# A change to a kernel

A Trainium2 kernel in Tile. Each change is traced through the code before it is run; then its result is given, and at the end why.

## The inputs

From the reference program:

~~~python
D_MODEL = 1024
BATCH = 1
SEQ = 2048
DEPTH = 1
CTX_LEN = 256
GRID_W = 64
RET_HEADS = 4
RET_DK = 128
RET_DV = 128
RET_CHUNK = 128
RET_W = RET_HEADS * RET_DV
RET_SCALE = RET_DK ** -0.5
ATT_HEADS = 8
ATT_KV_HEADS = 2
ATT_GROUP = ATT_HEADS // ATT_KV_HEADS
ATT_HD = 64
ATT_W = ATT_HEADS * ATT_HD
ATT_SCALE = ATT_HD ** -0.5
Q_BLOCK = 128
MIX_W = RET_W + ATT_W
D_FF = 4 * D_MODEL
ROPE_BASE = 10000.0
EPS = 1e-6
RQ_OFF = 0
RK_OFF = RQ_OFF + RET_HEADS * RET_DK
RV_OFF = RK_OFF + RET_HEADS * RET_DK
RG_OFF = RV_OFF + RET_W
AQ_OFF = RG_OFF + RET_W
AK_OFF = AQ_OFF + ATT_W
AV_OFF = AK_OFF + ATT_KV_HEADS * ATT_HD
D_IN = AV_OFF + ATT_KV_HEADS * ATT_HD
SPLIT_IDX = [RK_OFF, RV_OFF, RG_OFF, AQ_OFF, AK_OFF, AV_OFF]
kernel_name = "hybrid_retention_gqa_dit_layer"
_drawn_inputs = setup_inputs
def setup_inputs(seed: int = 0) -> dict:
    key = jax.random.key(seed)
    ks = jax.random.split(key, 17)
    f32 = jnp.float32
    nrm = lambda k, shape, s: jax.random.normal(k, shape, f32) * s
    base_rate = -(5.0 + jnp.arange(RET_HEADS, dtype=f32)) * np.float32(np.log(2.0))
    return {
        "x": nrm(ks[0], (BATCH, SEQ, D_MODEL), 1.0),
        "c": nrm(ks[1], (BATCH, D_MODEL), 1.0),
        "ctx": nrm(ks[2], (BATCH, CTX_LEN, D_MODEL), 1.0),
        "c_ctx": nrm(ks[3], (D_MODEL,), 1.0),
        "w_mod": nrm(ks[4], (DEPTH, D_MODEL, 6 * D_MODEL), 0.01),
        "b_mod": nrm(ks[5], (DEPTH, 6 * D_MODEL), 0.02),
        "norm1_g": 1.0 + nrm(ks[6], (DEPTH, D_MODEL), 0.02),
        "norm2_g": 1.0 + nrm(ks[7], (DEPTH, D_MODEL), 0.02),
        "w_in": nrm(ks[8], (DEPTH, D_MODEL, D_IN), D_MODEL ** -0.5),
        "w_out": nrm(ks[9], (DEPTH, MIX_W, D_MODEL), MIX_W ** -0.5),
        "ret_log_rate": base_rate[None, None, :] + nrm(ks[10], (DEPTH, 2, RET_HEADS), 0.05),
        "ret_gn_g": 1.0 + nrm(ks[11], (DEPTH, RET_W), 0.02),
        "q_norm_g": 1.0 + nrm(ks[12], (DEPTH, ATT_HD), 0.02),
        "k_norm_g": 1.0 + nrm(ks[13], (DEPTH, ATT_HD), 0.02),
        "w_ff1": nrm(ks[14], (DEPTH, D_MODEL, D_FF), D_MODEL ** -0.5),
        "w_ff2": nrm(ks[15], (DEPTH, D_FF, D_MODEL), D_FF ** -0.5),
        "final_norm_g": 1.0 + nrm(ks[16], (D_MODEL,), 0.02),
    }
def setup_inputs(seed=0):
    import zlib
    import numpy as np
    out = dict(_drawn_inputs(seed))
    spreads = {}
    factors = {'ctx': 4.538,
     'c_ctx': 7.475,
     'norm1_g': 8.0,
     'norm2_g': 8.0,
     'ret_gn_g': 8.0,
     'q_norm_g': 8.0,
     'k_norm_g': 8.0,
     'final_norm_g': 2.86}
    for name, (base, spread) in spreads.items():
        noise = np.random.default_rng([zlib.crc32(name.encode()), seed]).standard_normal(out[name].shape)
        drawn = base * np.exp(spread * noise) if base else spread * noise
        out[name] = jnp.asarray(drawn.astype(out[name].dtype))
    for name, factor in factors.items():
        out[name] = (out[name] * factor).astype(out[name].dtype)
    return out
~~~

## The kernel

This version passes the check below. Parts that the changes do not touch are left out, as marked.

~~~python
import math
from contextlib import ExitStack
import numpy as np
import concourse.bass as bass
import concourse.tile as tile
from concourse import mybir
from concourse._compat import with_exitstack
from concourse.masks import make_identity
F32 = mybir.dt.float32
F32R = mybir.dt.float32r
F16 = mybir.dt.float16
BF16 = mybir.dt.bfloat16
# ... lines 13 to 16 left out
PSUM = bass.MemoryType.PSUM
DRAM = bass.MemoryType.DRAM
P = 128
D = 1024
KT = D // P
SEQ = 2048
CTX = 256
NT = SEQ // P
NC = CTX // P
NK = NT + NC
H = 4
CH = 128
HD = 64
DFF = 4096
# ... lines 31 to 37 stand in the diff
C_RQ, C_RK, C_RV, C_RG, C_AQ, C_AKV = 0, 512, 1024, 1536, 2048, 2560
def f32(ap):
    return ap.bitcast(F32)
def bc(ap, shape):
    return ap.to_broadcast(shape)
@with_exitstack
def layer_kernel(ctx: ExitStack, tc: tile.TileContext, a: dict, out: bass.AP):
    nc = tc.nc
    mm = nc.tensor.matmul
    const = ctx.enter_context(tc.tile_pool(name="const", bufs=1, reuse_waits="tile"))
    dram = ctx.enter_context(tc.tile_pool(name="dram", bufs=1, space=DRAM))
# ... lines 49 to 65 left out
    rk_d = scratch("rk", NK, [P, 512])
    rv_d = scratch("rv", NK, [P, 512])
    rg_d = scratch("rg", NT, [P, 512])
    aq_d = scratch("aq", NT, [P, 2, 4, P], F16)
    qt_d = scratch("qt", NT, [P, 512])
    kt_d = scratch("kt", NT, [P, 512])
    av_d = dram.tile([P, 2, NK, HD], F32, name="av", tag="av")
    sf_d = scratch("sf", NT, [P, 512])
    wo_d = dram.tile([P, KT, 2, D], F16, name="wod", tag="wod")
    h2_d = scratch("h2", NT, [P, KT, P])
    x1_d = scratch("x1", NT, [P, D])
    hf_d = [scratch(f"hf{i}", 7, [P, 2, 4, 512], F16) for i in range(2)]
    w2f_d = [scratch(f"w2f{s}", 7, [P, 2, 2, 512], F16) for s in range(8)]
    w2g_d = scratch("w2g", 7, [P, 2, 2, 512], F16)
    gs_d = dram.tile([D], F32, name="gs", tag="gs")
    gate_d = [dram.tile([D], F32, name=f"gate{r}", tag=f"gate{r}") for r in range(2)]
    a1 = const.tile([P, 2, KT], F32, name="a1")
    s1 = const.tile([P, 2, KT], F32, name="s1")
    a2 = const.tile([P, KT], F32, name="a2")
    s2 = const.tile([P, KT], F32, name="s2")
# ... lines 86 to 89 left out
    scw = const.tile([P, 1], F32, name="scw")
    scv = const.tile([P, 1], F32, name="scv")
    gns = const.tile([P, 2], F32, name="gns")
    sco = const.tile([P, 1], F32, name="sco")
    def binade(x):
        nc.vector.tensor_scalar_max(x, x, 1e-15)
        nc.vector.tensor_single_scalar(x.bitcast(I32), x.bitcast(I32), 0x7F800000, op=ALU.bitwise_and)
    keep = ctx.enter_context(ExitStack())
    kp = keep.enter_context(tc.tile_pool(name="kp", bufs=1, reuse_waits="tile"))
    ks = kp.tile([P, 2, NK * P], F16, name="ks")
    wv = kp.tile([P, 2, NK, 2 * VL], F16, name="wv")
    inv = kp.tile([P, 1], F32, name="inv")
    dT, tf, tb = (kp.tile([P, 4, P], F32, name=n) for n in ("dT", "tf", "tb"))
    kd = kp.tile([P, 2, 4], F32, name="kd")
    cd = kp.tile([P, 2, 4], F32, name="cd")
    class Group:
# ... lines 106 to 121 stand in the diff
            if r < 8:
                k = ks[:, self.g, r % 4 * 512 : (r % 4 + 1) * 512]
                mm(m, self.qr[:, 0, h + r // 4], k, start=True, stop=True)
            else:
                for e in range(2):
                    k = ks[:, self.g, 2048:]
                    mm(m[:, 256 * e : 256 * e + 256], self.qr[:, 0, h + e], k, start=True, stop=True)
        def maximum(self, i):
            h, r = i // 9, i % 9
            m = self.m.pop(i)
            if r < 8:
                src, dst = m, self.nm[:, h, r // 4, r % 4 : r % 4 + 1]
            else:
                src, dst = m.rearrange("p (e k) -> p e k", e=2), self.nm[:, h, :, 4]
            nc.vector.tensor_reduce(dst, src, axis=AX.X, op=ALU.max, negate=True)
        def least(self, mt):
            self.mt = mt
# ... lines 139 to 146 stand in the diff
            nc.scalar.activation(self.qr[64:, 1], self.m[64:], AF.Copy, scale=1 / ROW)
        def rows2(self):
            lo = self.qr[96:, 1]
            nc.vector.scalar_tensor_tensor(lo, self.m[96:], 1 / ROW, lo, op0=ALU.mult, op1=ALU.subtract)
        def scores(self, kt):
            ps = self.s[kt] = psS.tile([P, 512], F32, name="st", tag="st")
            k = slice(kt * P, (kt + 1) * P)
            q = self.qr.rearrange("p x h t -> p x (h t)")
            mm(ps, ks[:, self.g, k], q[:, 0], start=True, stop=False)
            mm(ps, ks2[:, self.g, k], q[:, 1], start=False, stop=True)
        def exp(self, kt):
            if kt % 2 == 0:
                self.p[kt // 2] = pp.tile([P, 2, 512], F32, name="p32", tag="p32", bufs=4)
            nc.scalar.activation(self.p[kt // 2][:, kt % 2], self.s.pop(kt), AF.Exp, scale=HD**-0.5)
        def cast(self, j):
            hi = self.hi[j] = pp.tile([P, 2, 512], F16, name="phi", tag="phi", bufs=4)
            nc.scalar.activation(hi, self.p[j], AF.Copy)
        def low(self, j, i=None):
            if i in (None, 0):
                self.lo[j] = pp.tile([P, 2, 512], F16, name="plo", tag="plo", bufs=4)
            lo, p, hi = self.lo[j], self.p[j], self.hi[j]
            if i is None:
# ... lines 169 to 172 left out
        def values(self, j):
            if j == 0:
                self.o = psV.tile([P, 4, HD + 4], F32, name="o", tag="o")[:, :, : HD + 1]
            hi, lo = self.hi.pop(j), self.lo.pop(j)
            for i in range(2):
                v = wv[:, self.g, 2 * j + i]
                for h in range(4):
# ... lines 180 to 182 left out
                    last = 2 * j + i == NK - 1
                    more = {"skip_group_check": h > 0}
                    mm(o, lo[:, i, c], v[:, : HD + 1], start=first, stop=False, **more)
                    mm(o[:, :HD], hi[:, i, c], v[:, VL : VL + HD], start=False, stop=False, **more)
                    mm(o, hi[:, i, c], v[:, : HD + 1], start=False, stop=last, **more)
        def combine(self, ats):
            r = sm.tile([P, 4], F32, name="r", tag="r")
            nc.vector.reciprocal(r, self.o[:, :, HD])
            if self.g == 0:
                ats[self.t] = room_tile("ma")
            at = ats[self.t][:, 4 * HD * self.g : 4 * HD * (self.g + 1)]
            at = at.rearrange("p (h d) -> p h d", h=4)
# ... lines 195 to 200 stand in the diff
        hp = st.enter_context(tc.tile_pool(name="hp", bufs=1, reuse_waits="tile"))
        wp = st.enter_context(tc.tile_pool(name="wp", bufs=6, reuse_waits="tile"))
        sg = st.enter_context(tc.tile_pool(name="sg", bufs=2, reuse_waits="tile"))
        op = st.enter_context(tc.tile_pool(name="op", bufs=2, reuse_waits="tile"))
        sm = st.enter_context(tc.tile_pool(name="sm", bufs=3, reuse_waits="tile"))
        one = st.enter_context(tc.tile_pool(name="one", bufs=1, reuse_waits="tile"))
        psM = st.enter_context(tc.tile_pool(name="psM", bufs=2, space=PSUM, reuse_waits="tile"))
        psT = st.enter_context(tc.tile_pool(name="psT", bufs=2, space=PSUM, reuse_waits="tile"))
        psO = st.enter_context(tc.tile_pool(name="psO", bufs=3, space=PSUM, reuse_waits="tile"))
        st.enter_context(tc.manual_schedule())
        ORDER = [C_RV, C_RK, C_AKV, C_AQ, C_RG, C_RQ]
        TILES = [("c", i) for i in range(NC)] + [("l", i) for i in range(NT)]
        slots, base = [], {}
# ... lines 214 to 218 left out
        STEPS = ("dma", "mm", "turn", "copy", "work", "mix", "extra", "store")
        plan = {}
        def at(q, step, fn, *args):
            plan.setdefault((q, step), []).append((fn, args))
        cc = one.tile([P, KT, 2], F32, name="cc")
        cst = one.tile([P, KT, 2, 16], F32, name="cst", tag="macc")
        ones = one.tile([P, 32], F32, name="ones")
        n1 = one.tile([P, KT], F32, name="n1")
        n2 = one.tile([P, KT], F32, name="n2")
        g2 = one.tile([P, 2, 2, HD], F32, name="g2")
        gnb = one.tile([P, 512], F32, name="gnb")
        bk = one.tile([P, KT], F32, name="bk")
        lgp = one.tile([P, 10], F32, name="lgp")
        def columns(b, n):
            ps = psT.tile([P, 4, P], F32, name="psx", tag="psx")
# ... lines 234 to 237 left out
        class Modulation:
# ... lines 239 to 242 left out
            def load(self, k):
                n = 2 + self.q * 4 + k // 2
                self.w[k] = hp.tile([P, 2, 2, self.W], F32, name=f"wm{n}", tag=f"h{n}")
                for r in range(2):
                    rows = a["w_mod"][0, (k + r) * P : (k + r + 1) * P, : 2 * D]
                    src = rows.rearrange("p (i n) -> p i n", i=2)[:, :, self.q * self.W : (self.q + 1) * self.W]
                    nc.sync.dma_start(self.w[k][:, r], src)
            def product(self, k):
                if k == 0:
                    self.ps = psM.tile([P, 512], F32, name="mpm", tag="mp")
                w = self.w.pop(k)
                for r in range(2):
                    for i in range(2):
                        j = 2 * r + i
                        ps, c = self.ps[32 * j : 32 * j + 32, : self.W], cst[:, k + r].rearrange("p a b -> p (a b)")
                        mm(ps, c, w[:, r, i], start=k == 0, stop=k == KT - 2)
# ... lines 259 to 261 left out
            def shift_and_scale(self):
                f = slice(2 * self.q, 2 * self.q + 2)
                scale = sm.tile([P, 2, 2], F32, name="sc", tag="sc")
                for i, to in enumerate((s1[:, :, f].rearrange("p c j -> p j c"), scale)):
                    src = self.columns[:, :, i::2].rearrange("p j e c -> p j c e")
                    nc.vector.tensor_reduce(to, src, axis=AX.X, op=ALU.add)
                n = bc(n1[:, f].unsqueeze(2), [P, 2, 2])
                to = a1[:, :, f].rearrange("p c j -> p j c")
                nc.vector.scalar_tensor_tensor(to, scale, 1.0, n, op0=ALU.add, op1=ALU.mult)
# ... lines 271 to 280 left out
        def later_rows(j, use, qs):
            x = {}
            def load(i, k):
                w = x[i, k] = sg.tile([P, 2, 512], F32, name="wmr", tag="wmr")
                src = a["w_mod"][0, k * P : (k + 2) * P, (j + i) * 512 : (j + i + 1) * 512]
                nc.sync.dma_start(w, src.rearrange("(k p) n -> p k n", p=P))
# ... lines 287 to 298 left out
                    x["ps"] = psM.tile([P, 512], F32, name="mps", tag="mps", bufs=1)
# ... lines 300 to 307 left out
            for n, q in enumerate(qs):
                i, k = n // 4, n % 4 * 2
                at(q - 3, "dma", load, i, k)
                at(q, "extra", add, i, k)
                if k == KT - 2:
                    at(q + 2, "turn", sums, i)
            at(q + 1, "store", biases)
            at(q + 4, "work", whole)
# ... lines 316 to 322 left out
        def turned(fn):
            def turn(x):
                x["ps"] = columns(x["b"][:64], 4)
            def use(x, q):
                at(q, "turn", turn, x)
                at(q + 1, "work", lambda: fn(x["ps"][:, :, :, 0]))
# ... lines 329 to 334 left out
        hs, xs = {}, {}
        def load_x(m):
            kind, i = TILES[m]
            x = xs[m] = xp.tile([P, D], F32, name=f"x_{kind}{i}", tag="x")
            src = a["ctx"] if kind == "c" else a["x"]
# ... lines 340 to 344 left out
        def root(m):
            xs["r", m] = rsqrt(sm, xs.pop(("ss", m)), 1, 1.0 / D, "x")
        def normal(m):
            nc.vector.tensor_scalar_mul(xs[m], xs[m], xs.pop(("r", m)))
        ts = {}
        def turn_h(m, p):
            if p == 0:
                hs[m] = hp.tile([P, 2, KT, P], F16, name=f"h{m}", tag=f"h{m}")
            ps = ts[m, p] = psT.tile([P, 4, P], F32, name="psx", tag="psx")
            for j in range(4):
                nc.tensor.transpose(ps[:, j], xs[m][:, (4 * p + j) * P : (4 * p + j + 1) * P], ident)
        def modulate(m, p):
            c, f = (1 if TILES[m][0] == "c" else 0), slice(4 * p, 4 * p + 4)
            t = tp.tile([P, 4, P], F32, name="t", tag="t")
            nc.vector.tensor_tensor(t, ts[m, p], bc(a1[:, c, f].unsqueeze(2), [P, 4, P]), op=ALU.mult)
            nc.gpsimd.tensor_tensor(t, t, bc(s1[:, c, f].unsqueeze(2), [P, 4, P]), op=ALU.add)
            ts[m, p] = t
        def high_h(m, p):
            nc.scalar.activation(hs[m][:, 0, 4 * p : 4 * p + 4], ts[m, p], AF.Copy)
        def low_h(m, p):
            f = slice(4 * p, 4 * p + 4)
            nc.vector.tensor_tensor(hs[m][:, 1, f], ts.pop((m, p)), hs[m][:, 0, f], op=ALU.subtract)
        def first_turn(m):
            return 2 * m - (3 if m < 4 else 4 if m < 8 else 5 if m < 12 else 6)
        for m in range(2, len(TILES)):
            q = first_turn(m)
            if m > 3:
                at(max(0, first_turn(m - 4) + 2 if m > 5 else 0), "dma", load_x, m)
            if m > 2:
                at(max(0, q - 3), "copy", squares, m)
                at(max(0, q - 2), "work", root, m)
                at(max(1, q - 1), "mix", normal, m)
            for p in range(2):
                at(q + p, "turn", turn_h, m, p)
                at(q + p + 1, "work", modulate, m, p)
                at(q + p + 2, "copy", high_h, m, p)
                at(q + p + 2, "mix", low_h, m, p)
        class Weights:
            def __init__(self, col, width):
                self.col, self.width, self.raw, self.parts = col, width, {}, {}
            def fetch(self, k):
                if k == 0:
                    self.sums = sm.tile([P, KT], F32, name="ws", tag="ws", bufs=2)
# ... lines 388 to 390 left out
            def bound(self, k):
                for r in range(2):
                    junk = tp.tile([P, D], BF16, name="junk", tag="junk", bufs=1)
                    to = self.sums[:, k + r : k + r + 1]
                    nc.scalar.activation(junk[:, : self.width], self.raw[k][:, r, : self.width], AF.Abs, accum_out=to)
            def greatest(self):
                m = self.m = sm.tile([P, KT + 2], F32, name="wm8", tag="wm8", bufs=2)
                e = m[:, KT : KT + 1]
# ... lines 399 to 402 left out
            def spread(self):
                self.ps = psT.tile([P, 4, P], F32, name="psx", tag="psx")[:, 0]
                mm(self.ps, self.x, ident, start=True, stop=True)
            def scales(self):
                m, s = self.m, self.sums
                e, self.so = m[:, KT : KT + 1], m[:, KT + 1 :]
# ... lines 409 to 413 left out
            def split(self, k):
                hi = wp.tile([P, 2, 512], F16, name="whi", tag="whi")
                lo = wp.tile([P, 2, 512], F16, name="wlo", tag="wlo")
# ... lines 417 to 424 left out
            def prepare(self, q0, q1):
                for i in range(4):
                    at(q0 + 2 + i, "dma", self.fetch, 2 * i)
                    at(q0 + 9 + 2 * i, "extra", self.bound, 2 * i)
                at(q0 + 17, "work", self.greatest)
                at(q0 + 19, "turn", self.spread)
                at(q0 + 20, "work", self.scales)
                for k, q in zip(range(0, KT, 2), (q0 + 22, q0 + 24, q1 - 2, q1 - 1)):
                    at(q, "mix", self.split, k)
# ... lines 434 to 450 left out
        class Row:
# ... lines 452 to 554 left out
            def turn(self):
                self.pt = psT.tile([P, 4, P], F32, name="psx", tag="psx")
                for h in range(4):
                    nc.tensor.transpose(self.pt[:, h], self.y[:, h * P : (h + 1) * P], ident)
# ... lines 559 to 567 left out
            def gate_bound(self):
                to = wmx[:, 72 + self.i : 73 + self.i]
# ... lines 570 to 594 left out
                self.pt = psT.tile([P, 4, P], F32, name="psx", tag="psx")
# ... lines 596 to 602 left out
            ps = x["ps"] = psT.tile([P, 4, P], F32, name="psx", tag="psx")
            for j in range(n):
                nc.tensor.transpose(ps[:, j], m[:, j], ident)
        def value_parts(q0):
            x = {}
            def load():
                nc.vector.memset(wv[:, :, :, HD : HD + 1], 1.0)
                for i in range(3):
                    x[i] = xp.tile([P, 2, 6, HD], F32, name="vn", tag="x")
                    nc.sync.dma_start(x[i], av_d[:, :, 6 * i : 6 * i + 6])
                w = xp.tile([P, P + 8], F32, name="vma", tag="x")
                x["m"], x["r"], x["s"], x["e"] = w[:, :P], w[:, P : P + 4], w[:, P + 4 : P + 5], w[:, P + 5 : P + 6]
# ... lines 615 to 622 left out
            def turn():
                spread(x, x["m"].unsqueeze(1), 1)
            def scale():
                e = x["e"]
                nc.vector.tensor_reduce(e, x["ps"][:, 0], axis=AX.X, op=ALU.max)
# ... lines 628 to 643 left out
        def maxima(i, q):
            x = {}
            def load():
                w = x[0] = sg.tile([P, D], F32, name="wm", tag="wm", bufs=4)
                if i < 32:
                    src = a["w_ff1"][0, i // 4 * P : (i // 4 + 1) * P, i % 4 * D : (i % 4 + 1) * D]
                elif i < 64:
                    src = a["w_ff2"][0, (i - 32) * P : (i - 31) * P, :]
                else:
                    src = a["w_out"][0, (i - 64) * P : (i - 63) * P, :]
                nc.sync.dma_start(w, src)
            def greatest():
                to = wmx[:, i : i + 1]
# ... lines 657 to 663 left out
        def ff_scales(q0):
            x = {}
            def load():
                w = x["w"] = xp.tile([P, D], F32, name="fs", tag="x")
                x["m"] = w[:, 4:516].rearrange("p (a b) -> p a b", a=4)
                x["g"] = xp.tile([P, D], F32, name="fg", tag="x")
                nc.sync.dma_start(x["g"], gate_d[1].partition_broadcast(P))
# ... lines 671 to 680 left out
            def turn():
                spread(x, x["m"], 4)
            def whole():
                b = x["b"] = sm.tile([P, 16], F32, name="fsb", tag="fsb", bufs=1)
                nc.vector.tensor_reduce(b[:, :4], x["ps"], axis=AX.X, op=ALU.max)
# ... lines 686 to 721 left out
            at(q0, "dma", load)
            at(q0 + 1, "extra", greatest)
            at(q0 + 3, "turn", turn)
            at(q0 + 4, "work", whole)
            at(q0 + 6, "extra", scales)
            at(q0 + 8, "extra", down_scales)
            at(q0 + 9, "store", store_down)
        def output_forms(q0):
            x = {}
            def load():
                x["g", 1] = hp.tile([P, D], F32, name="og", tag="h1")
                nc.sync.dma_start(x["g", 1], gate_d[0].partition_broadcast(P))
            def greatest():
                w = x["w"] = xp.tile([P, D], F32, name="ow", tag="x")
# ... lines 736 to 741 left out
            def turn():
                spread(x, x["m"], 2)
            def whole():
                b = x["b"] = sm.tile([P, 4], F32, name="osb", tag="osb", bufs=1)
                nc.vector.tensor_reduce(b[:, :2], x["ps"][:, :2], axis=AX.X, op=ALU.max)
# ... lines 747 to 759 left out
            def gates(i):
                g = x["g", 1]
                if i == 0:
                    x["g", 0] = hp.tile([P, D], F32, name="og", tag="h2")
                v = (x["b"][:, 1:2], inv)[i]
                nc.vector.tensor_scalar(x["g", i], g, x["b"][:, 3:4], v, op0=ALU.mult, op1=ALU.mult)
            def fetch(i):
                k, n = i // 2 * 2, i % 2
                w = x[i] = hp.tile([P, 2, 512], F32, name="ow", tag=f"h{3 + i}")
                src = a["w_out"][0, k * P : (k + 2) * P, n * 512 : (n + 1) * 512]
                nc.sync.dma_start(w, src.rearrange("(k p) n -> p k n", p=P))
            def gate(i):
# ... lines 772 to 778 stand in the diff
                f = x["f", i]
                nc.vector.tensor_tensor(f[:, :, 1], x[i], f[:, :, 0], op=ALU.subtract)
            def store(i):
                k, n = i // 2 * 2, i % 2
                queue = nc.scalar if i > 4 else nc.sync
                queue.dma_start(wo_d[:, k : k + 2, :, n * 512 : (n + 1) * 512], x["f", i])
            at(q0 - 4, "dma", load)
            at(q0, "extra", greatest)
            at(q0 + 2, "turn", turn)
            at(q0 + 3, "work", whole)
            at(q0 + 5, "extra", scales)
            for i in range(2):
                at(q0 + 6 + i, "extra", gates, i)
            for i in range(KT):
                q = q0 + 8 + 3 * i
                at(q - 4, "dma", fetch, i)
                at(q, "work", gate, i)
                at(q + 1, "copy", high, i)
                at(q + 1, "extra", low, i)
                at(q + 2, "store", store, i)
        def decay_tables(q0, q1):
            x = {}
            def load():
                x["rel"] = sg.tile([P, 4, P], F32, name="rel", tag="wm", bufs=4)
                nc.sync.dma_start(x["rel"], a["rel"])
                w = x["w"] = sg.tile([P, D], F32, name="dw", tag="wm", bufs=4)
                x["lg"], x["pos"] = lgp[:, :8], lgp[:, 8:10]
                nc.sync.dma_start(w[:, :8], a["ret_log_rate"][0].rearrange("a b -> (a b)").partition_broadcast(P))
                nc.sync.dma_start(x["pos"], a["pos"])
# ... lines 808 to 847 left out
            at(q0, "dma", load)
            for i in range(4):
                at(q0 + 4 + i, "extra", rates, i)
                at(q0 + 8 + i, "extra", tables, i)
            at(q1, "extra", rest)
        def forward_states(c, q):
            x = {}
            def load():
                x["k"] = sg.tile([P, 2, 512], F32, name="rkv", tag="wm", bufs=4)
                for i, src in enumerate((rk_d, rv_d)):
                    nc.sync.dma_start(x["k"][:, i], src[c])
# ... lines 859 to 863 left out
                x["ps"] = psM.tile([P, 4, P], F32, name="mpr", tag="mps", bufs=1)
# ... lines 865 to 867 left out
            def update():
                old = states.get("s")
                s = x["s"] = states["s"] = sg.tile([P, 4, P], F32, name="rst", tag="wst", bufs=4)
                if old is None:
# ... lines 872 to 877 left out
            def store():
                queue = nc.scalar if c >= NK - 5 else nc.sync
                queue.dma_start(sf_d[c - 1].rearrange("p (h d) -> p h d", h=4), x["s"])
            at(q - 5, "dma", load)
            at(q - 2, "mix", weigh)
            at(q, "turn", product)
# ... lines 884 to 897 stand in the diff
            ((4, store_gate(0)), (6, turned(shift2)), (8, turned(scale2)), (10, store_gate(1)))
        ):
            later_rows(j, use, row_slots[8 * n : 8 * n + 8])
        big = [rk + 2 * i for i in range(18)] + [rg + 2 * i for i in range(14)]
        sums = [rk - 8 + 2 * i for i in range(4)] + [akv + 2 * i for i in range(18)]
        sums += [aq + 2 * i + 1 for i in range(16)] + [rg + 28, rg + 30]
        for n, q in sorted(enumerate(big + sums), key=lambda x: x[1]):
            maxima(n, q)
        decay_tables(8, rq)
        value_parts(rg + 18)
        output_forms(rq + 2)
        ff_scales(rq + 16)
# ... lines 910 to 916 stand in the diff
        nc.gpsimd.memset(rows[64:], 0.0)
        for i in range(2):
            nc.sync.dma_start(rows[32 * i : 32 * i + 32], a["b_mod"][0, i * D : (i + 1) * D].partition_broadcast(32))
        nc.scalar.activation(cc, cc, AF.Silu)
        nc.vector.tensor_copy(cst, bc(cc.unsqueeze(3), [P, KT, 2, 16]))
        nc.vector.memset(ones, 1.0)
        first = weights[0]
        mods = [Modulation(q, rows) for q in range(4)]
        loads = [[lambda q=q, k=k: mods[q].load(k) for k in range(0, KT, 2)] for q in range(4)]
# ... lines 926 to 933 left out
        def modulation(q, *beside):
            for k in range(0, KT, 2):
# ... lines 936 to 978 left out
        at(3, "extra", balance, g2)
# ... lines 980 to 984 left out
    attn = ctx.enter_context(ExitStack())
    side = ctx.enter_context(ExitStack())
    def pool(stack, name, bufs=1, **kw):
        return stack.enter_context(tc.tile_pool(name=name, bufs=bufs, reuse_waits="tile", **kw))
    pp = pool(attn, "pp", 3)
    qp = pool(attn, "qp")
    vp = pool(attn, "vp")
    psS = pool(attn, "psS", 2, space=PSUM)
    psV = pool(attn, "psV", space=PSUM)
    sm = pool(side, "sm2", 3, side="right")
    xp = pool(side, "wx", 2, side="right")
    banks = ctx.enter_context(ExitStack())
    psX = pool(banks, "psX", space=PSUM, side="right")
    ks2 = vp.tile([P, 2, NK * P], F16, name="ks2")
    unit = vp.tile([P, 1], F32, name="unit")
    nc.vector.tensor_tensor(unit, ident[:, 64:65], ident[:, 96:97], op=ALU.add)
    nc.vector.tensor_tensor(unit, unit, ident[:, 80:81], op=ALU.add)
# ... lines 1002 to 1009 stand in the diff
        nc.vector.tensor_copy(ks2[64:, g, s], bc(unit[64:], [64, 768]))
    def bank(i, shape=(P, 4, P)):
        return psX.tile(list(shape), F32, name=f"bank{i}", tag=f"bank{i}")
    events = {}
    def on(k, phase, fn, *args):
        events.setdefault((k, phase), []).append((fn, args))
# ... lines 1016 to 1018 left out
    chain, settled = [], set()
    def link():
        if chain:
            chain.pop(0)()
# ... lines 1023 to 1025 left out
    def rsqrt_chain(src, n, scale, tag, chain=chain, eps=EPS):
        v, y = (sm.tile([P, n], F32, name=f"c{x}_{tag}", tag=f"c{x}_{tag}") for x in "vy")
        chain.append(lambda: nc.gpsimd.tensor_scalar(v, src, scale, eps, op0=ALU.mult, op1=ALU.add))
        chain.append(lambda: nc.gpsimd.tensor_tensor(y, v, half[:, :n], op=ALU.pow))
        return y
    LAG = 22
    ats = {}
# ... lines 1033 to 1051 stand in the diff
                on(k + i + 1, "exp", g.exp, i)
            for j in range(NK // 2):
                on(k + 2 * j + 3, "cast", g.cast, j)
                if j in POOL_PAIRS:
# ... lines 1056 to 1060 left out
            k += NK + 7
            on(k, "early", g.combine, ats)
        return NK * len(groups) + LAG + 10
    room = ctx.enter_context(ExitStack())
    rp = pool(room, "rp", side="right")
    BUFS = {"orv": 3, "ork": 2, "okw": 2, "oo": 2, "sb": 2, "ma": 2}
    wo = rp.tile([P, KT, 2, D], F16, name="wo")
# ... lines 1068 to 1071 left out
    def retention(k0):
# ... lines 1073 to 1084 left out
        def product(c, b, hs):
            if 0 in hs:
                x["ps", c] = bank(b)
            for h in hs:
                mm(x["ps", c][:, h], x["kw", c][:, h], x["rv", c][:, h], start=True, stop=True)
        def update(d, c, old, to, tag, hs):
            if 0 in hs:
                x[to] = room_tile(tag, shape=(P, 4, P))
            t, ps = x[to], x["ps", c]
            if old is None:
                nc.scalar.activation(t[:, hs[0] : hs[0] + 2], ps[:, hs[0] : hs[0] + 2], AF.Copy)
                return
            for h in hs:
# ... lines 1098 to 1102 left out
        def score(c, hs):
            if 0 in hs:
                x["ps", c] = bank(0)
            for h in hs:
                mm(x["ps", c][:, h], x["kt", c][:, h], x["qt", c][:, h], start=True, stop=True)
        def mask(c):
            nc.vector.tensor_tensor(new("at", c), x.pop(("ps", c)), dT, op=ALU.mult)
        def head(c, h):
            if h == 0:
                x["po", c] = bank(1)
# ... lines 1113 to 1116 left out
        def stats(c, hs):
            if 0 in hs:
                x["st", c] = sm.tile([P, 4, 6], F32, name="bn", tag="bn")
                x["mv", c] = sm.tile([P, 4, 2], F32, name="mv", tag="mv")
            for h in hs:
                nc.vector.bn_stats(x["st", c][:, h], x["po", c][:, h])
            for h in hs:
                nc.vector.bn_aggr(x["mv", c][:, h], x["st", c][:, h])
        def root(c):
# ... lines 1126 to 1128 left out
            chain.insert(
                -1, lambda: nc.gpsimd.tensor_scalar(mr, mv[:, :, 0], -1.0, 1.0, op0=ALU.mult, op1=ALU.mult)
            )
            chain.append(lambda: nc.gpsimd.tensor_tensor(mr, mr, r, op=ALU.mult))
            chain.append(lambda: settled.add(("gn", c)))
# ... lines 1134 to 1181 left out
    def output_weights(k0):
        for k in range(0, KT, 2):
            on(k0 + 2 * k, "dma", lambda k=k: nc.sync.dma_start(wo[:, k : k + 2], wo_d[:, k : k + 2]))
    PLACES = (0, 1, 2, 3, 5, 6, 7, 8, 11, 12, 13, 14, 16, 17, 18, 19)
    def output_tile(t, k, last):
# ... lines 1187 to 1194 left out
                nc.tensor.transpose(y["ps"][:, q], src[:, q * P : (q + 1) * P], ident)
# ... lines 1196 to 1200 left out
                nc.vector.tensor_tensor(y[w, 1], y["ps"], y[w, 0], op=ALU.subtract)
# ... lines 1202 to 1220 left out
        def root():
            y["r"] = rsqrt_chain(y["ss"], 1, 1.0 / D, "f")
            chain.append(lambda: settled.add(("f", t)))
        def norm(q):
            if q == 0:
                settle(("f", t))
                y["xn"] = y["x"] if t < 2 else xp.tile([P, D], F32, name="xn", tag="xr", bufs=3)
            c = slice(q * 512, (q + 1) * 512)
            nc.scalar.activation(y["xn"][:, c], y["x"][:, c], AF.Copy, scale=y["r"])
        def turn_x(q):
            ps = y["ps", q] = bank(q if t > 1 else 1 - q if last else 1)
            for i in range(4):
                nc.tensor.transpose(ps[:, i], y["xn"][:, (4 * q + i) * P : (4 * q + i + 1) * P], ident)
        def modulate(q):
            s = slice(4 * q, 4 * q + 4)
            u = y["u", q] = xp.tile([P, 4, P], F32, name="u", tag="u")
            nc.vector.tensor_tensor(u, y["ps", q], bc(a2[:, s].unsqueeze(2), [P, 4, P]), op=ALU.mult)
# ... lines 1238 to 1244 left out
        on(k - 10, "cast", part, "r", 0)
        on(k - 9, "early", part, "r", 1)
        on(k - 6, "pe", transpose, "a")
        on(k - 5, "cast", part, "a", 0)
        on(k - 4, "early", part, "a", 1)
        on(k - 2, "dma", fetch_x)
# ... lines 1251 to 1253 left out
        for j, at in enumerate(places):
            on(k + at, "pe", product, j // 8, j % 8)
        on(k + places[7] + 1 + (not last), "early", add, 0)
        made = k + places[15] + 1
        on(made, "early", add, 1)
        on(made, "cast", square)
        on(made + 1, "dma", store_x)
# ... lines 1261 to 1267 left out
        for q in range(2):
            at = k + (31 + q if t == 1 else 25 + 2 * q)
            on(at, "pe", turn_x, q)
            on(at + 1, "early", modulate, q)
            on(at + 1, "late", shift_, q)
            on(at + 2, "dma", store_h, q)
        return made, at + 3
    halves = [list(range(NT - 1, NT // 2 - 1, -1)), list(range(NT // 2 - 1, -1, -1))]
    def difference(x, to, p, q, at=None):
        if at:
            x[to] = x[at]
        else:
            x[to] = xp.tile(list(x[p].shape), F32, name="hs", tag="hu", bufs=3)
        nc.gpsimd.tensor_tensor(x[to], x[p], x[q], op=ALU.subtract)
    def h_pair(hf, j):
        x = {}
        def fetch(g):
            w = xp.tile([P, KT, P], F32, name="hb", tag="hb", bufs=2)
# ... lines 1286 to 1289 left out
        def form(i, w):
            f = xp.tile([P, 2, 4, P], F16, name="hp", tag=("hp", "u")[hf * i % 2], bufs=2)
# ... lines 1292 to 1302 left out
            fn(*at)
        return [lambda at=at: step(*at) for at in steps] + [store]
    for i in range(3):
        on(19 + 2 * i, "begin", more_keys, 0, i)
# ... lines 1307 to 1313 stand in the diff
            pairs0 = last
        if t in halves[0][4:]:
            for i, step in enumerate(h_pair(0, 11 - t)):
                on(pairs0 + 2 + 80 * (11 - t) + (i if i < 2 else 4 * i), "dma" if i < 2 else "late", step)
# ... lines 1318 to 1324 left out
    early_ff = ctx.enter_context(ExitStack())
    late_ff = ctx.enter_context(ExitStack())
# ... lines 1327 to 1333 left out
    def open_late():
        room.close()
        ff["w2"] = pool(late_ff, "fw2", 4, side="right")
        ff["u"] = pool(late_ff, "fu", 2, side="right")
        ff["a"] = pool(late_ff, "fa", 8, side="right")
        ff["sm"] = pool(late_ff, "fsm", 2, side="right")
    raw1, w1, hs = {}, {}, {}
    def fetch_w1(b):
        f0 = b % NB * FB
        for i in range(2):
            w = xp.tile([P, D], F32, name="w1r", tag="xr", bufs=3).rearrange("p (k n) -> p k n", k=4)
# ... lines 1345 to 1348 left out
    def sum_w1(b, to, x, y, op):
        s = raw1[b, to] = xp.tile([P, 4, P], F32, name="w1s", tag="w1s", bufs=4)
# ... lines 1351 to 1355 left out
    def form_w1(b, n):
        w = w1[b, n] = ff["w1"].tile([P, 2, 4, P], F16, name="w1f", tag="w1f")
# ... lines 1358 to 1362 left out
    def fetch_h(hf, n):
        h = hs[n] = ff["h"].tile([P, 2, 4, HALF], F16, name="hf", tag="hf")
# ... lines 1365 to 1368 left out
    def up_part(b, n, k):
# ... lines 1370 to 1373 left out
        whi, wlo = (w1[b, n][:, x, k] for x in range(2))
        hi, lo = (hs[n][:, x, k] for x in range(2))
        more = {"skip_group_check": not first}
        mm(pu[c], whi, hi, start=first and k == 0, stop=False, **more)
        mm(pu[c], whi, lo, start=False, stop=False, **more)
# ... lines 1379 to 1381 left out
    def up_out(b, n):
        x = rs.setdefault(b, {})
        ps = pu[UP[n][2]]
        def add(to, y):
            nc.vector.tensor_tensor(to, ps, y, op=ALU.add)
            return to
        def copy(name):
            x[name] = new_r(name)
            nc.scalar.activation(x[name], ps, AF.Copy)
        if n == 0:
            copy("v")
        elif n == 1:
            x["a11"] = add(x["v"], x["v"])
        elif n == 2:
            copy("q")
# ... lines 1397 to 1410 left out
    def sum_r(b, to, x, y, op, at=None):
# ... lines 1412 to 1423 left out
    def at(g, fn, *args, first=False):
        at_unit.setdefault((max(g, 4), first and g >= 4), []).append((fn, args))
# ... lines 1426 to 1451 left out
    DOWN = [("a11", "b11", "A", "u"), ("a12", "b21", "A", (0, 0)), ("s2", "t2", "B", "u")]
# ... lines 1453 to 1455 left out
    def w2_job(b, load, do, gated=False):
# ... lines 1457 to 1477 left out
        def store(w):
            to = w2g_d if gated else w2f_d[b // 2]
# ... lines 1480 to 1494 left out
        for w, k, first in forms_at:
            do(k + late, form, w, first=first)
            do(k + late + (not first), lower, w, first=not first)
            load(k + late + 1 + (not first), store, w)
# ... lines 1499 to 1502 left out
    def load_w2(s, n):
        last = s % NS == NS - 1
        assert all((b, W2[n], last) in stored for b in (2 * (s % NS), 2 * (s % NS) + 1)), (s, n)
        w = w2[s, n] = ff["w2"].tile([P, 2, 2, HALF], F16, name="w2t", tag="w2t")
        nc.sync.dma_start(w, (w2g_d if last else w2f_d[s % NS])[n])
    accs, pd, sums = [None] * NM, {}, {}
    LAST = [("A", (0, 0)), ("B", (0, 0)), ("A", (0, 1)), ("C", (4, 1)), ("C", (0, 1)), ("A", (4, 1)), ("A", (4, 0))]
# ... lines 1510 to 1518 left out
        ps = pd[c, m]
# ... lines 1520 to 1526 left out
    def down_out(s, n, m):
        _, _, c, to = DOWN[n]
        if s == 2 * NS - 1:
            c, to = LAST[n]
        ps = pd[c, m]
        new = s % NS == 0
        gated = s % NS == NS - 1
        if to == "u":
# ... lines 1535 to 1539 left out
        else:
            if new and n in (1, 3):
                accs[to[0] + m] = ff["a"].tile([P, D], F32, name="acc", tag="acc")
            new &= n in (1, 3, 4, 6)
            o = quadrant(m, to)
# ... lines 1545 to 1554 left out
    rows = {}
    def fetch_rows(hf, m, q):
        x = rows[m, q] = xp.tile([P, HALF], F32, name="x1", tag="hu", bufs=3)
        nc.sync.dma_start(x, x1_d[halves[hf][q[0] + m]][:, q[1] * HALF : (q[1] + 1) * HALF])
    def gated_rows(m, q):
        o = quadrant(m, q)
        nc.gpsimd.tensor_tensor(o, o, g2b[0][:, q[1] * HALF : (q[1] + 1) * HALF], op=ALU.mult)
        nc.gpsimd.tensor_tensor(o, o, rows.pop((m, q)), op=ALU.add)
    def square(m, ss, c=slice(0, D), i=0):
        junk = xp.tile([P, D], BF16, name="junk", tag="u", bufs=2)
# ... lines 1565 to 1576 left out
        else:
            nc.vector.scalar_tensor_tensor(o, o, r[m], ff["fg"][:, c], op0=ALU.mult, op1=ALU.mult)
    def leave(hf, m, c=slice(0, D)):
        t = halves[hf][m]
        nc.sync.dma_start(out[0, t * P : (t + 1) * P, c], accs[m][:, c])
    g2b = []
    def fetch_gate():
        g2b.append(xp.tile([P, D], F32, name="g2b", tag="g2b", bufs=1))
        nc.sync.dma_start(g2b[0], gs_d.partition_broadcast(P))
    def prelude(k0):
        on(k0 - 8, "dma", fetch_w1, 0)
        on(k0 - 2, "late", sum_w1, 0, *SUMS1[0])
        on(k0 - 1, "late", sum_w1, 0, *SUMS1[1])
        on(k0, "begin", open_early)
        for n in range(7):
            on(k0 + (n // 2 if n < 4 else 12 + 2 * n), "dma", fetch_h, 0, n)
# ... lines 1593 to 1596 left out
        on(k0 + 16, "dma", fetch_w1, 1)
        on(k0 - 12, "dma", fetch_gate)
# ... lines 1599 to 1603 left out
    def early_job(b, k0):
        w2_job(
            b,
            lambda k, fn, *args: on(k0 + 3 * k, "dma", fn, *args),
# ... lines 1608 to 1613 left out
    PHASES = ("begin", "scores", "piece", "maximum", "early", "exp", "cast", "low", "chain", "pe", "values")
    PHASES += ("late", "dma")
    with tc.manual_schedule():
# ... lines 1617 to 1621 left out
        assert not events and not chain
# ... lines 1623 to 1649 left out
        def fetch_final():
            ff["fg"] = xp.tile([P, D], F32, name="fgb", tag="hb", bufs=2)
# ... lines 1652 to 1801 left out
~~~

## The check

Each version is built for the chip and then run in the instruction-level simulator with its race detector on. The run must end, and the outputs must be finite and agree with the reference within bounds. A version can fail by a data race, a semaphore race, a deadlock, NaN or inf, wrong values, a read of memory that it has not written, or a refusal by the build. The simulator fills memory that was never written with NaN and refuses most reads of bytes that still belong to an earlier tile. Tile gives a tile its slot at its first write; tiles of one tag take their slots in the order in which the code first writes them, while other ready work may be reordered; a deadlock over slots is found when the kernel is built.

## Change 1, to the kernel above

~~~diff
--- before.py
+++ after.py
@@ -31,7 +31,7 @@
 EPS = 1e-6
 RSC = 128.0 ** -0.5
 PSHIFT = 8
-EARLY = 1
+EARLY = 2
 ROW = 8192.0
 VL = HD + 8
 POOL_PAIRS = (0, 2, 4, 6, 7)
@@ -106,16 +106,15 @@
         def __init__(self, n, t, g):
             self.n, self.t, self.g = n, t, g
             self.p, self.hi, self.lo, self.s, self.m = {}, {}, {}, {}, {}
-        def load(self, pool=None, tag="qr", bufs=5):
-            self.qr = (pool or qp).tile([P, 2, 4, P], F16, name="qr", tag=tag, bufs=bufs)
+        def load(self, to=None):
+            self.qr = qp.tile([P, 2, 4, P], F16, name="qr", tag="qr", bufs=5) if to is None else to
             q = self.qr.rearrange("p x (j e) t -> p x j e t", e=2)
             for e in range(2):
                 src = aq_d[self.t][64 * e : 64 * e + 64, :, 2 * self.g : 2 * self.g + 2]
                 nc.sync.dma_start(q[:64, :, :, e], src)
                 nc.sync.dma_start(q[64:, 0, :, e], src[:, 0])
         def minima(self, pool):
-            tag = f"nm{self.n}" if self.n < EARLY else "nm"
-            self.nm = pool.tile([P, 2, 2, 5], F32, name="nm", tag=tag)
+            self.nm = pool.tile([P, 2, 2, 5], F32, name="nm", tag="nm")
         def piece(self, i, pool=None, tag="mp", bufs=2):
             m = self.m[i] = (pool or psS).tile([P, 512], F32, name="mp", tag=tag, bufs=bufs)
             h, r = i // 9 * 2, i % 9
@@ -139,8 +138,8 @@
             nm = self.nm.rearrange("p a b c -> p (a b) c")
             for c in (64, 96):
                 nc.vector.tensor_reduce(mt[:, :, c], nm, axis=AX.X, op=ALU.min)
-        def turn(self):
-            self.m = psS.tile([P, 4, P], F32, name="mp", tag="mp", bufs=3)
+        def turn(self, ps=None):
+            self.m = psS.tile([P, 4, P], F32, name="mp", tag="mp", bufs=3) if ps is None else ps()
             for h in range(4):
                 nc.tensor.transpose(self.m[:, h], self.mt[:, h], ident)
         def rows(self):
@@ -195,6 +194,9 @@
             nc.vector.tensor_tensor(at, self.o[:, :, :HD], bc(r.unsqueeze(2), [P, 4, HD]), op=ALU.mult)
     order = [(t, g) for t in range(NT - 1, -1, -1) for g in range(2)]
     groups = [Group(n, *o) for n, o in enumerate(order)]
+    def clear_rows(mt):
+        nc.gpsimd.memset(mt, 0.0)
+        nc.gpsimd.memset(mt[:, :, 80], PSHIFT * math.log(2.0) * HD**0.5)
     with ExitStack() as st:
         xp = st.enter_context(tc.tile_pool(name="xp", bufs=4, reuse_waits="tile"))
         tp = st.enter_context(tc.tile_pool(name="tp", bufs=4, reuse_waits="tile"))
@@ -772,7 +774,7 @@
                 g = x["g", i // 4][:, i % 2 * 512 : (i % 2 + 1) * 512]
                 nc.gpsimd.tensor_tensor(x[i], x[i], bc(g.unsqueeze(1), [P, 2, 512]), op=ALU.mult)
             def high(i):
-                p, tag = (xp, "x") if i < 2 else (hp, f"h{1 + i}")
+                p, tag = (xp, "x") if i < 2 else (hp, f"h{1 + i if i < 5 else 6 + i}")
                 x["f", i] = p.tile([P, 2, 2, 512], F16, name="of", tag=tag)
                 nc.scalar.activation(x["f", i][:, :, 0], x[i], AF.Copy)
             def low(i):
@@ -884,14 +886,28 @@
             at(q + 1, "work", update)
             if c > 0:
                 at(q + 3, "store", store)
-        def first_maxima(n, pool, tag, bufs, q_load, qs):
-            g = groups[n]
-            at(q_load, "dma", g.load, pool, tag, bufs)
-            at(q_load, "dma", g.minima, kp)
+        def first_groups(q_load, qs, q_turn):
+            g = groups[0]
+            def load():
+                both = hp.tile([P, EARLY, 2, 4, P], F16, name="qr", tag="h0")
+                for n in range(EARLY):
+                    groups[n].load(both[:, n])
+                g.minima(kp)
+            def clear():
+                mt = g.mt = wp.tile([P, 4, P], F32, name="mt", tag="whi")
+                clear_rows(mt)
+            def bank():
+                return psT.tile([P, 4, P], F32, name="psx", tag="psx")
+            at(q_load, "dma", load)
             assert len(qs) == NK
             for i, q in enumerate(qs):
                 at(q, "turn", g.piece, i, psM, "mp")
                 at(q + 1, "work", g.maximum, i)
+            at(q_turn - 2, "mix", clear)
+            at(q_turn - 1, "extra", lambda: g.least(g.mt))
+            at(q_turn, "turn", g.turn, bank)
+            at(q_turn + 1, "copy", g.rows)
+            at(q_turn + 1, "work", g.rows2)
         rk, akv, aq, rg, rq = (base[c] for c in (C_RK, C_AKV, C_AQ, C_RG, C_RQ))
         row_slots = [rk + 2 * i + 1 for i in range(18)] + [rg + 2 * i + 1 for i in range(14)]
         for n, (j, use) in enumerate(
@@ -910,7 +926,7 @@
         states = {}
         for c in range(NK - 1):
             forward_states(c, rq + 4 + c * 29 // 16)
-        first_maxima(0, hp, "h0", 1, aq + 20, [rg + i * 30 // 17 for i in range(NK)])
+        first_groups(aq + 20, [rg + i * 30 // 17 for i in range(NK)], rq + 5)
         nc.sync.dma_start(cc, a["cc"])
         nc.sync.dma_start(n1, a["n1"])
         rows = sg.tile([P, D], F32, name="rows", tag="wm", bufs=4)
@@ -1002,8 +1018,7 @@
     nc.vector.tensor_scalar_mul(unit, unit, ROW)
     mts = [vp.tile([P, 4, P], F32, name=f"mt{i}") for i in range(2)]
     for mt in mts:
-        nc.gpsimd.memset(mt, 0.0)
-        nc.gpsimd.memset(mt[:, :, 80], PSHIFT * math.log(2.0) * HD**0.5)
+        clear_rows(mt)
     def more_keys(g, i):
         s = slice(i * 768, (i + 1) * 768)
         nc.scalar.activation(ks2[:64, g, s], ks[:64, g, s], AF.Copy)
@@ -1033,19 +1048,17 @@
     def attention():
         for n, g in enumerate(groups):
             k = NK * n
+            if n >= EARLY:
+                on(k - 14, "dma", g.load)
             if n > 0:
-                on(k - 14 if n >= EARLY else k + NK - 6, "dma", g.load)
-            else:
-                on(k + 2, "dma", g.load)
-            if n >= EARLY:
                 on(k - 1, "late", g.minima, sm)
                 for i in range(NK):
                     on(k + i, "piece", g.piece, i, psS, "mp", 3)
                     on(k + i + 1, "maximum", g.maximum, i)
-            on(k + NK, "chain", g.least, mts[n % 2])
-            on(k + NK + 2, "scores", g.turn)
-            on(k + NK + 2, "cast", g.rows)
-            on(k + NK + 3, "early", g.rows2)
+                on(k + NK, "chain", g.least, mts[n % 2])
+                on(k + NK + 2, "scores", g.turn)
+                on(k + NK + 2, "cast", g.rows)
+                on(k + NK + 3, "early", g.rows2)
             k += LAG
             for i in range(NK):
                 on(k + i, "scores", g.scores, i)
@@ -1307,7 +1320,7 @@
         on(26 + 4 * i, "late", more_keys, 1, i)
     done = attention()
     retention(25)
-    output_weights(44)
+    output_weights(60)
     for n, t in enumerate(range(NT - 1, -1, -1)):
         made_at, last = output_tile(t, R0 + 43 + RF * n, n == NT - 1)
         if t == halves[0][4]:
~~~

### Trace

1. Hunks in order.
- `EARLY = 2`: constant.
- `Group.load(to=None)`: the qr tile comes from `qp` (tag "qr", 5 bufs) or from a given view. `minima`: tag is always "nm".
- `turn(ps=None)`: the PSUM tile comes from `psS` "mp" or from a callable.
- `clear_rows(mt)`: two GpSimd memsets, factored out.
- `high`: tags for i = 5, 6, 7 go from h6, h7, h8 to h11, h12, h13.
- `first_groups`: one `hp` tile `both` on tag h0, `mt` on `wp` tag "whi", a `psT` "psx" bank, and least/turn/rows/rows2 for group 0.
- The call adds `rq + 5`.
- `mts` use `clear_rows`.
- `attention`: no reload for groups 0 and 1, no least/turn/rows for group 0.
- `output_weights(60)` instead of 44.

2. Shape of `both`: [P, 2, 2, 4, 128] F16 is 2·2·4·128·2 = 4096 bytes per partition. The h0 slot held `[P, 2, KT, P]` F16, 2·8·128·2 = 4096 bytes, so the slot does not grow. `both[:, n]` is [P, 2, 4, P], the shape `load` rearranges. Loads fill `q[:64]` for both x, and `q[64:, 0]`. What remains is `qr[64:, 1]`, written by `rows`.

3. Is h0 free at aq+20? It was `hs[0]`, a context tile, and the old code put group 0's qr there at the same step. Group 1 reads `aq_d[15]` at j 2:4 in the same step, where group 0 reads 0:2. The store that fills `aq_d` is left out; the old load already needed this scratch tile at aq+20, but whether one store writes all four j is not printed.

4. Group 0 maxima: qs = rg + i·30//17. i=0 gives rg, i=9 gives rg+15, i=17 gives rg+30. The last `maximum` runs at rg+31 "work". The even `rg` spacing over 16 tiles puts rq at rg+32. `clear` is at rq+3 "mix", `least` at rq+4 "extra", `turn` at rq+5, `rows` at rq+6 "copy", `rows2` at rq+6 "work". STEPS puts copy before work. Each consumer comes after its producer, and these are tracked tile accesses.

5. Contents of mt: `clear_rows` zeroes all 128 columns and sets column 80; `least` sets 64 and 96 on VectorE. The transpose reads all of mt, all of it written. `self.m` is read at partitions 64: and 96:. `qr[64:, 1]` is thus complete before the first `scores`.

6. Slot for mt: 4·128·4 = 2048 bytes, and `whi` is 2·512·2 = 2048. The tag has 6 buffers. RQ is last in ORDER, so its four pairs are live and no later weight is prepared; 4+1 ≤ 6. Could mt wait on a whi that waits on mt? Its readers are one PE turn two steps on, so no cycle arises.

7. PSUM "psx" has 2 buffers. At rq+4 `output_forms` turns into one, read by `whole` at rq+5 "work". Group 0's turn at rq+5 takes another. If a Row turn also needs one, PE waits for a VectorE or ScalarE reader of an older bank, whose input was produced earlier on PE. The group's own readers come a step later, so no loop closes. GpSimd, which cannot access PSUM, only clears mt in SBUF.

8. `high` tags: output q is rq+10+3i. i=5 writes h11 at rq+26, i=6 writes h12 at rq+29, i=7 writes h13 at rq+32. Fetches use h3 to h10, so none meets these. With RQ tiles in ascending order, hs[11], hs[12], hs[13] are last multiplied near rq+18, rq+20, rq+22, before these writes. For i=2, 3, 4 the tags stay h3, h4, h5. Each tile is [P,2,2,512] F16 = 4096 bytes. The slot order of RQ is left out, but fetching h3 at rq+6 fits only the ascending order.

9. The attention side. Group 0 scores run at 22 to 39; group 1 pieces at 18 to 35, `rows` at 38, scores at 40 to 57. All read or write `both`. It comes from `hp`, entered on `st`, and the `with ExitStack()` ends before `pp`, `qp`, `vp` open. Does a later tile take those bytes first? The old code reloaded group 0 at step 2 and group 1 at 12 into `qp`, so this is a new lifetime beyond the pool's scope.

10. Estimate of the overlap. Left pools of attention: p32 16 KiB, phi 8, plo 8, qr 10, ks2 9, mts 4, near 55 KiB. In `st`, xp holds 16 KiB and tp about 10 before hp, which has up to 18 slots of 4 KiB, 72 KiB. The Modulation loads use h2 to h17; if they are placed before h0, h0 starts near 90 KiB past the common base, above attention's left pools. The placement order is not printed. On the right, `wo` is 8·2·1024·2 = 32 KiB and is the first `rp` tile. Its first write moves from 44 to 60.

11. Does 60 clear the last reader? Group 1's last `scores` is 18+22+17 = 57, and group 1's `rows` write at 38 is earlier. So a `wo` over h0 is first written after every listed access; at 44 it would have preceded fourteen of them. A wait for the old tile's accessors then points only backward. Step order alone does not order the sync queue's DMA against PE; that order needs the release, which depends on all accessors of the tile. Whether accesses made after the pool closes are counted is not stated; the printed lines show no contradiction.

12. Is `wo` ready for its readers? Loads come at 60, 64, 68, 72. Group 1 `combine` is at 18+22+18+7 = 65, so the "a" transpose at k−6 requires k of at least about 71. Products of k-tiles 0, 2, 4, 6 then fall at 71, 73, 76, 78, each later than its load.

13. Remaining attention: group 1 uses mts[1] at 36, group 2 mts[0] at 54; group 2 loads at 22 into one of 5 qr buffers. `minima` in `kp` makes one "nm", the rest come from `sm`. Group 0's removed turn frees a psS rotation and leaves nothing waiting on it.

14. Weighing: no certain fault follows from the printed lines. The riskiest access is the read of `both` at steps 18 to 57 after `hp` closes; `output_weights(60)` is the line that keeps the likely overlapping tile behind it. If that fails, a slot deadlock would come first. A pass is the likelier forecast, with real doubt on this lifetime.

Verdict before the run: it passes the check (chance of passing: 62 in 100).

### Result

The version deadlocked.

~~~text
DeadlockException: Deadlock detected!
Tile mp_6892 (needed by I-6893, InstMatmult from kernel.py::123) is waiting for a slot of tag 'mp' (without tag= or offset=, a tile's tag is its name) of pool 'psS' (bufs=3); all of that tag's slots are held by mp_6876, mp_6880, mp_6883.
If the tiles on a line above must be live at the same time, raise bufs= for their tag or give some of them another tag.
  line 1811, in kernel: with tile.TileContext(nc, schedule_with_timeline_sim=True) as tc:
~~~

## Trying a fix

Line 123 is the product in `Group.piece`. In the steps that the id gaps suggest, `mp_6876`, `mp_6880` and `mp_6883` are group 1's first three pieces and `mp_6892` the fourth. The three slots wait for `maximum` on VectorE. Ahead of the first `maximum`, at step 19, stands `more_keys(0, 0)`, which first writes `ks2`. `both` lies in `hp`, whose bytes the attention pools take over. Likely `ks2` lies over it: its first write waits for the release of `both`, which needs group 1's later pieces and scores, and these wait for `mp`. The line at fault is `both = hp.tile(...)`, once the reload into `qp` is gone. `both` needs bytes that no attention tile first written before the last read of `both` takes. A pool opened before `st` and closed with `attn` gives them wherever h0 lay.

~~~diff
--- before.py
+++ after.py
@@ -108,5 +108,5 @@
             self.p, self.hi, self.lo, self.s, self.m = {}, {}, {}, {}, {}
         def load(self, to=None):
-            self.qr = qp.tile([P, 2, 4, P], F16, name="qr", tag="qr", bufs=5) if to is None else to
+            self.qr = qp.tile([P, 2, 4, P], F16, name="qr", tag="qr", bufs=3) if to is None else to
             q = self.qr.rearrange("p x (j e) t -> p x j e t", e=2)
             for e in range(2):
@@ -195,4 +195,6 @@
     order = [(t, g) for t in range(NT - 1, -1, -1) for g in range(2)]
     groups = [Group(n, *o) for n, o in enumerate(order)]
+    attn = ctx.enter_context(ExitStack())
+    firstq = attn.enter_context(tc.tile_pool(name="firstq", bufs=1, reuse_waits="tile"))
     def clear_rows(mt):
         nc.gpsimd.memset(mt, 0.0)
@@ -352,5 +354,5 @@
         def turn_h(m, p):
             if p == 0:
-                hs[m] = hp.tile([P, 2, KT, P], F16, name=f"h{m}", tag=f"h{m}")
+                hs[m] = (hp if m else firstq).tile([P, 2, KT, P], F16, name=f"h{m}", tag=f"h{m}")
             ps = ts[m, p] = psT.tile([P, 4, P], F32, name="psx", tag="psx")
             for j in range(4):
@@ -890,5 +892,5 @@
             g = groups[0]
             def load():
-                both = hp.tile([P, EARLY, 2, 4, P], F16, name="qr", tag="h0")
+                both = firstq.tile([P, EARLY, 2, 4, P], F16, name="qr", tag="h0")
                 for n in range(EARLY):
                     groups[n].load(both[:, n])
@@ -999,5 +1001,4 @@
                     fn(*args)
         assert not plan, list(plan)
-    attn = ctx.enter_context(ExitStack())
     side = ctx.enter_context(ExitStack())
     def pool(stack, name, bufs=1, **kw):
~~~

`both` keeps its own 4096 bytes until `attn` closes, so no first write waits for its release. Tag h0 moves whole out of `hp`, and two `qr` buffers of 2048 bytes go, so neither phase should grow. Three suffice: group n loads at 18n - 14 and group n - 3 has its last score at 18n - 15. The remaining risks are a left-out use of h0, a left-out closing order, or a value fault in the early turn that the deadlock hid. Chance of passing: 80 in 100.

The patched version passed the check.

The run confirms that `both` in a pool of its own ends the deadlock; the patched version was not run on a chip. The patch cures the fault. It gives up two `qr` buffers, and no run tested that cut alone. That `ks2` was the overlapping tile is a guess at an unprinted layout.

## Why change 1 failed

The rule comes from the pool semantics: a tile that takes bytes of a closed pool waits for the old tile's release, and the release depends on all of its accessors, those after the close included. Before the change the reads of the `hp` tile ended inside `st`, since group 0 was loaded again into `qp`, and group 1 was loaded only there. No attention tile's first write then waited for an attention read of it.

On a chip. The build stops while the instructions are being ordered, so no program exists and nothing reaches a chip.

The trace in hindsight. Step 9 saw the decisive fact, a tile read beyond its pool's scope. Step 10 then rested on a guessed layout ("above attention's left pools") that it admitted was not printed. Step 11 tested one successor, `wo`, and concluded that the wait "points only backward". The same test on a tile first written before the last read, such as `ks2`, points forward to reads as late as 57. Step 14 did name a slot deadlock as the alternative, but ranked it below a pass. It also relied on `output_weights(60)` to protect the lifetime. Change 1 had that line and still deadlocked, so the line was not enough.

Step 9 also says that the old code reloaded group 1 at 12. With `EARLY = 1` that was its only load, at `k - 14` = 4. In step 11, `wo` loaded from 44 in "dma", the last phase of a step, would have preceded thirteen group 1 score steps, 45 to 57, not fourteen. Step 13 says that removing group 0's turn leaves nothing waiting. That is true, but it looked past who empties group 1's `mp` tiles.

To carry over. When a change lets a tile be read after the pool it came from has closed, test every tile of the pools opened next that could take its bytes: if any of the remaining reads cannot run until such a tile is first written, whether through its data, through a slot or through the order of an engine's queue, the wait is a cycle. An unprinted layout is then a risk to weigh, not a line that closes the question.
